# A change to a kernel

A Trainium2 kernel in raw Bass. Each change is traced through the code before it is run; then its result is given, and at the end why.

## The inputs

From the reference program:

~~~python
D_MODEL = 1024
BATCH = 1
SEQ = 256
DEPTH = 2
CHUNK = 64
D_MIX = D_MODEL
D_POOL = D_MIX // 2
POOL_WINDOWS = (2, 4, 8, 16)
N_POOL_GROUPS = len(POOL_WINDOWS)
POOL_GROUP = D_POOL // N_POOL_GROUPS
D_MLSTM = D_MIX - D_POOL
N_MLSTM_HEADS = 4
MLSTM_HEAD_DIM = D_MLSTM // N_MLSTM_HEADS
CONV_WIDTH = 4
D_IN = D_POOL + 4 * D_MLSTM + 2 * N_MLSTM_HEADS
D_FF_DENSE = ((8 * D_MODEL // 3 + 127) // 128) * 128
N_EXPERTS = 8
TOP_K = 2
D_FF_EXPERT = 7 * D_MODEL // 2
N_DENSE_LAYERS = (DEPTH + 1) // 2
N_MOE_LAYERS = DEPTH // 2
ALPHA = (2 * DEPTH) ** 0.25
BETA = (8 * DEPTH) ** -0.25
LN_EPS = 1e-5
kernel_name = "hybrid_pool_mlstm_moe_deepnorm"
_drawn_inputs = setup_inputs
def setup_inputs(seed: int = 0) -> dict:
    key = jax.random.key(seed)
    ks = jax.random.split(key, 24)
    f32 = jnp.float32
    H = N_MLSTM_HEADS
    nrm = lambda k, shape, scale: jax.random.normal(k, shape, f32) * scale
    x = nrm(ks[0], (BATCH, SEQ, D_MODEL), 1.0)
    w_in = nrm(ks[1], (DEPTH, D_MODEL, D_IN), D_MODEL ** -0.5)
    gate_bias0 = jnp.concatenate([jnp.zeros((H,), f32), jnp.linspace(3.0, 6.0, H, dtype=f32)])
    b_gates = gate_bias0[None, :] + nrm(ks[2], (DEPTH, 2 * H), 0.1)
    conv_w = nrm(ks[3], (DEPTH, CONV_WIDTH, 2 * D_MLSTM), CONV_WIDTH ** -0.5)
    conv_b = nrm(ks[4], (DEPTH, 2 * D_MLSTM), 0.02)
    pool_w = nrm(ks[5], (DEPTH, N_POOL_GROUPS, POOL_GROUP, POOL_GROUP), POOL_GROUP ** -0.5)
    pool_scale = 1.0 + nrm(ks[6], (DEPTH, D_POOL), 0.1)
    mlstm_g = 1.0 + nrm(ks[7], (DEPTH, D_MLSTM), 0.1)
    w_out = nrm(ks[8], (DEPTH, D_MIX, D_MODEL), BETA * D_MIX ** -0.5)
    ln1_g = 1.0 + nrm(ks[9], (DEPTH, D_MODEL), 0.05)
    ln1_b = nrm(ks[10], (DEPTH, D_MODEL), 0.02)
    ln2_g = 1.0 + nrm(ks[11], (DEPTH, D_MODEL), 0.05)
    ln2_b = nrm(ks[12], (DEPTH, D_MODEL), 0.02)
    wg_dense = nrm(ks[13], (N_DENSE_LAYERS, D_MODEL, D_FF_DENSE), D_MODEL ** -0.5)
    wu_dense = nrm(ks[14], (N_DENSE_LAYERS, D_MODEL, D_FF_DENSE), D_MODEL ** -0.5)
    wd_dense = nrm(ks[15], (N_DENSE_LAYERS, D_FF_DENSE, D_MODEL), BETA * D_FF_DENSE ** -0.5)
    w_router = nrm(ks[16], (N_MOE_LAYERS, D_MODEL, N_EXPERTS), D_MODEL ** -0.5)
    b_router = nrm(ks[17], (N_MOE_LAYERS, N_EXPERTS), 0.01)
    wg_exp = nrm(ks[18], (N_MOE_LAYERS, N_EXPERTS, D_MODEL, D_FF_EXPERT), D_MODEL ** -0.5)
    wu_exp = nrm(ks[19], (N_MOE_LAYERS, N_EXPERTS, D_MODEL, D_FF_EXPERT), D_MODEL ** -0.5)
    wd_exp = nrm(ks[20], (N_MOE_LAYERS, N_EXPERTS, D_FF_EXPERT, D_MODEL), BETA * D_FF_EXPERT ** -0.5)
    return {"x": x, "w_in": w_in, "b_gates": b_gates, "conv_w": conv_w, "conv_b": conv_b,
            "pool_w": pool_w, "pool_scale": pool_scale, "mlstm_g": mlstm_g, "w_out": w_out,
            "ln1_g": ln1_g, "ln1_b": ln1_b, "ln2_g": ln2_g, "ln2_b": ln2_b,
            "wg_dense": wg_dense, "wu_dense": wu_dense, "wd_dense": wd_dense,
            "w_router": w_router, "b_router": b_router,
            "wg_exp": wg_exp, "wu_exp": wu_exp, "wd_exp": wd_exp}
def setup_inputs(seed=0):
    import zlib
    import numpy as np
    out = dict(_drawn_inputs(seed))
    spreads = {}
    factors = {'conv_b': 8.0, 'b_router': 18.616}
    for name, (base, spread) in spreads.items():
        noise = np.random.default_rng([zlib.crc32(name.encode()), seed]).standard_normal(out[name].shape)
        drawn = base * np.exp(spread * noise) if base else spread * noise
        out[name] = __import__('jax').numpy.asarray(drawn.astype(out[name].dtype))
    for name, factor in factors.items():
        out[name] = (out[name] * factor).astype(out[name].dtype)
    return out
~~~

## The kernel

This version passes the check below. Parts that the changes do not touch are left out, as marked.

~~~python
from contextlib import ExitStack
import numpy as np
import concourse.bass as bass
from concourse import mybir
F32 = mybir.dt.float32
F32R = mybir.dt.float32r
I32 = mybir.dt.int32
ALU = mybir.AluOpType
ACT = mybir.ActivationFunctionType
AX_X = mybir.AxisListType.X
P = 128
T = 256
TT = T // P
D = 1024
DK = D // P
HALF = 512
LAYERS = 2
HEADS = 4
DH = 128
GROUPS = 4
TAPS = 4
PAD = TAPS - 1
D_POOL = 512
D_MLSTM = 512
GATE_COL = D_POOL + 4 * D_MLSTM
F_DENSE = 2816
F_EXP = 3584
E = 8
TOP_K = 2
FBLK = 512
DENSE_BLOCKS = -(-F_DENSE // FBLK)
EBLK = 1024
EXP_WIDTH = [EBLK, EBLK, EBLK, 512]
EXP_BLOCKS = len(EXP_WIDTH)
assert sum(EXP_WIDTH) == F_EXP
ALPHA = (2 * LAYERS) ** 0.25
EPS = 1e-5
QK_SCALE = DH ** -0.5
WIDE, NARROW = 128, 64
ITEM_CAP = [WIDE, NARROW, WIDE, NARROW, WIDE, NARROW, WIDE, NARROW]
ITEM_RANK = [0, 4, 1, 5, 2, 6, 3, 7]
MAX_OVER = 4
MAX_ITEMS = E + MAX_OVER
PAIRS = E // 2 - 1
UNIT = 2048
RAW = 6
RING = RAW + 3
SPLIT = 3
AHEAD = SPLIT - 1
MIXER_KINDS = [(k, h) for k in "qkvpo" for h in range(2)] + [("w", h) for h in range(4)]
MIXER_UNITS = len(MIXER_KINDS)
DENSE_CHUNKS = F_DENSE // P
DENSE_LAST = DENSE_CHUNKS - 4 * (DENSE_BLOCKS - 1)
assert DENSE_LAST == 2
ITEM_UNITS = 3 * F_EXP * D // (P * UNIT)
assert ITEM_UNITS % SPLIT == 0
def block_order(blocks):
    out = []
    for b in range(blocks):
        out += [("g", b), ("u", b)]
        if b:
            out.append(("d", b - 1))
    return out + [("d", blocks - 1)]
DENSE_ORDER = [(k, b, h) for k, b in block_order(DENSE_BLOCKS) for h in range(2 if b < DENSE_BLOCKS - 1 else 1)]
ITEM_ORDER = [(k, b, q) for k, b in block_order(EXP_BLOCKS) for q in range(EXP_WIDTH[b] * D // (P * UNIT))]
assert len(ITEM_ORDER) == ITEM_UNITS
DENSE_UNITS = len(DENSE_ORDER)
# ... lines 68 to 70 left out
def mixer_unit(l, kind, half):
    return MIXER_UNIT0[l] + MIXER_KINDS.index((kind, half))
def dense_unit(kind, b, half=0):
    return DENSE_UNIT0 + DENSE_ORDER.index((kind, b, half))
def dense_chunks(b):
    return min(4, DENSE_CHUNKS - 4 * b)
def last_unit(kind, b):
    return max(u for u, (k, n, _) in enumerate(ITEM_ORDER) if (k, n) == (kind, b))
GATE_END = {last_unit("g", b): b for b in range(EXP_BLOCKS)}
UP_END = {last_unit("u", b): b for b in range(EXP_BLOCKS)}
DOWN_START = {ITEM_ORDER.index(("d", b, 0)): b for b in range(EXP_BLOCKS)}
TURN = {10: 0, 20: 1, 32: 2, 38: 3}
SCATTER = {2: 0, 4: 1, 6: 2, 8: 3}
STEP_SLOTS, STEP_PICK = 16, 20
GATHER = {33: 0, 38: 1}
TAKE = {36: 0, 40: 1}
C_ID, C_TRI, C_ONES = 0, 128, 256
C_IOTA = C_ONES + T
C_LT = C_IOTA + P
C_INV = C_LT + E * E
C_CE = C_INV + GROUPS * 16
C_RANK = C_CE + E
C_CAP = C_RANK + E
C_BIG = C_CAP + E
C_SEL = C_BIG + E
C_END = C_SEL + HEADS * P
R_LN = {(1, "g"): 0, (1, "b"): 16, (2, "g"): 32, (2, "b"): 48}
R_CONVB, R_POOLS, R_MG, R_CONVW = 64, 80, 88, 96
class Steps:
    def __init__(self, eng, sem, base=0):
        self.eng, self.sem, self.base, self.n = eng, sem, base, 0
    def add(self, ins):
        ins.then_inc(self.sem, 1)
        self.n += 1
    def wait(self):
        self.eng.wait_ge(self.sem, self.base + self.n)
    def then(self, ins):
        self.add(ins)
        self.wait()
def build(nc, x, w_in, b_gates, conv_w, conv_b, pool_w, pool_scale, mlstm_g, w_out, ln1_g, ln1_b, ln2_g, ln2_b,
          wg_dense, wu_dense, wd_dense, w_router, b_router, wg_exp, wu_exp, wd_exp, consts, out):
    with ExitStack() as ctx:
        def sb(name, shape, dt=F32):
            return ctx.enter_context(nc.sbuf_tensor(name, shape, dt))
        def sem(name):
            return ctx.enter_context(nc.semaphore(name))
# ... lines 117 to 123 left out
        XG, EH = DK * P, (EBLK + 512) // P * P
        parts = sb("parts", [P, 2 * (XG + EH) + TT * P + P], F32R)
        ln_row = sb("ln_row", [P, 2, D])
        cst = sb("cst", [P, C_END])
# ... lines 128 to 138 left out
        ARENA = 9080
        arena = sb("arena", [P, ARENA])
        at = [0]
        def shaped(v, shape):
            if len(shape) == 1:
                return v
            names = "abcd"[:len(shape)]
            return v.rearrange(f"p ({' '.join(names)}) -> p {' '.join(names)}",
                               **{k: s for k, s in zip(names, shape)})
        def carve(shape, start=None):
            if start is not None:
                at[0] = start
            n = int(np.prod(shape))
            v = arena[:, at[0]:at[0] + n]
            at[0] += n
            assert at[0] <= ARENA
            return shaped(v, shape)
# ... lines 156 to 161 left out
        POOL_CONVS = (3, 6)
        DVE_CONVS = tuple(c for c in range(8) if c not in POOL_CONVS)
# ... lines 164 to 172 left out
        r_i, r_f, r_l, r_negm, r_m = (rows[0:HEADS, n, :] for n in range(5))
        y_hi, y_lo = (shaped(parts[:, n * 2048:(n + 1) * 2048], [8, T]) for n in range(2))
        cols = sb("cols", [P, 2, TT, HEADS])
        guard = sb("guard", [P, TT, HEADS])
# ... lines 177 to 182 left out
        dh = carve([2, T])
        dh_hi, dh_lo = (shaped(parts[:, n * 2048:(n + 1) * 2048], [2, 4, T]) for n in range(2))
        xt_hi, xt_lo = (x[:].rearrange("p k t -> p (k t)").rearrange("p (t d) -> p t d", t=TT) for x in (x_hi, x_lo))
        xg_hi, xg_lo = (shaped(parts[:, n * XG:(n + 1) * XG], [DK, P]) for n in range(2))
        fold = parts[:, XG:2 * XG]
        eh_hi, eh_lo = (shaped(parts[:, 2 * XG + n * EH:2 * XG + (n + 1) * EH], [EH // P, P]) for n in range(2))
        pick = shaped(parts[:, 2 * (XG + EH):2 * (XG + EH) + TT * P], [TT, P])
        shift = parts[:, 2 * (XG + EH) + TT * P:]
        esg = carve([EBLK], 2048)
        eh = carve([EBLK])
# ... lines 193 to 222 left out
        psum = ctx.enter_context(nc.psum_tensor("bank", [P, 8, HALF], F32))
        bank = [psum[:, n, :] for n in range(8)]
        ident = cst[:, C_ID:C_ID + P]
        tri = cst[:, C_TRI:C_TRI + P]
# ... lines 227 to 264 left out
        def par_col(name, layer, k):
            if name in R_LN:
                c = R_LN[name] + DK * layer + k
            elif name == "conv_b":
                c = R_CONVB + 8 * layer + k
            elif name == "pool_scale":
                c = R_POOLS + 4 * layer + k
            elif name == "mlstm_g":
                c = R_MG + 4 * layer + k
            else:
                c = R_CONVW + (layer * TAPS + name[1]) * 8 + k
            return par[:, c:c + 1]
        SUM_BANKS = [(0, 1), (4, 5)]
        TURN_BANKS = [(2, 3), (6, 7)]
        NORM = {1: (1, 0), 2: (2, 0), 3: (1, 1), 4: (2, 1)}
        Y_PARTS = [(slice(None), slice(0, 2)), (slice(None), slice(2, 4))] + \
                  [(slice(None), slice(GROUPS, 8), slice(t * P, (t + 1) * P)) for t in range(TT)]
        SCORE_BANKS = (5, 6, 7, 4)
        PV_BANKS = (7, 6)
        POOL_BANKS = (5, 2)
        GATHER_BANKS = ((3, 7), (2, 6))
        FIRST_BANKS = ((4, 6), (5, 7))
        TAIL_BANKS = (2, 3, 6, 7)
        GATE, UP = 2, 6
        def wide_bank(n, width, rows=P):
            return psum[0:rows, n:n + 2, :].rearrange("p a b -> p (a b)")[:, 0:width]
        def turned_fills(b):
            return min(2 * b + 2, 2 * EXP_BLOCKS - 1)
        FILLS = turned_fills(EXP_BLOCKS - 1)
        def rows_of(w, r0, n):
            return w[r0:r0 + n * P, :].rearrange("(k p) n -> p k n", p=P)
        def mixer_source(l, kind, half):
            if kind == "w":
                return rows_of(w_out[l], 2 * P * half, 2)
            c0 = {"p": 0, "q": D_POOL, "k": D_POOL + D_MLSTM, "v": D_POOL + 2 * D_MLSTM,
                  "o": D_POOL + 3 * D_MLSTM}[kind]
            return rows_of(w_in[l], 4 * P * half, 4)[:, :, c0:c0 + FBLK]
        def dense_source(kind, b, half):
            if kind == "d":
                return rows_of(wd_dense[0], b * FBLK + 2 * P * half, 2)
            w = wg_dense if kind == "g" else wu_dense
            if b == DENSE_BLOCKS - 1:
                return rows_of(w[0], 0, DK)[:, :, b * FBLK:]
            return rows_of(w[0], 4 * P * half, 4)[:, :, b * FBLK:(b + 1) * FBLK]
        def expert_source(kind, b, half, e):
            w = {"g": wg_exp, "u": wu_exp, "d": wd_exp}[kind][0, e].rearrange("(k p) n -> p k n", p=P)
            if kind == "d":
                k0 = EBLK // P * b + 2 * half
                return w[:, k0:k0 + 2, :]
            kn = UNIT // EXP_WIDTH[b]
            return w[:, kn * half:kn * (half + 1), b * EBLK:b * EBLK + EXP_WIDTH[b]]
        def parts_of(n, width):
            return tuple(w[:, n % SPLIT, :].rearrange("p (k n) -> p k n", n=width) for w in (w_hi, w_lo))
        def chunk_event(l, kind, c):
            if c == (TT if kind == "v" else 4) - 1:
                return unit_done, mixer_unit(l, kind, 1) + 1
            before = {"q": 0, "k": 3, "v": 6, "p": 7, "o": 10}[kind]
            return chunk_done, CHUNKS0[l] + before + c + 1
        def dense_event(c):
            b = c // 4
            if c % 4 == dense_chunks(b) - 1:
                return unit_done, dense_unit("u", b, 1 if b < DENSE_BLOCKS - 1 else 0) + 1
            return chunk_done, DENSE_CHUNKS0 + 3 * b + c % 4 + 1
        CHUNKS_MIXER = 3 + 3 + 1 + 3 + 3 + 3
        CHUNKS_DENSE = 3 * (DENSE_BLOCKS - 1) + (DENSE_LAST - 1) + 3
        CHUNKS0 = [0, CHUNKS_MIXER + CHUNKS_DENSE]
        DENSE_CHUNKS0 = CHUNKS_MIXER
        def sum_event(s, t, n):
            l = (s - 1) // 2
            if (t, n) == (TT - 1, 1):
                return unit_done, DENSE_UNIT0 + DENSE_UNITS if s == 2 else mixer_unit(l, "w", 3) + 1
            return chunk_done, (CHUNKS_MIXER + CHUNKS_DENSE if s == 2 else CHUNKS0[l] + CHUNKS_MIXER) - 3 + 2 * t + n + 1
        def xf_event(s, t, n):
            return (xf_act, xf_dve)[n], 4 * (TT * s + t + 1)
# ... lines 339 to 341 left out
        def slot(n):
            if n < MOE_UNIT0:
                return raw[:, n % RAW, :]
            u = (n - MOE_UNIT0) % ITEM_UNITS % RING
            return raw[:, (MOE_UNIT0 + u) % RAW, :] if u < RAW else spare[u - RAW]
        def landing(n, i=0):
            if n < MOE_UNIT0:
                return landed[n % RAW], 16 * (n // RAW + 1)
            j, u = divmod(n - MOE_UNIT0, ITEM_UNITS)
            per_item = len(range(u % RING, ITEM_UNITS, RING))
            return fetched[u % RING], (i + j) * (16 * per_item) + 16 * (u // RING + 1)
        block = ctx.enter_context(nc.Block())
        @block.sync
        def _(sp):
# ... lines 356 to 370 left out
            def load(n, src, i=0, first=False):
                k, c = src.shape[1], src.shape[2]
                slot_free(n, i, first)
                dst = slot(n).rearrange("p (k n) -> p k n", n=c)[:, 0:k, :]
                sp.dma_start(dst, src).then_inc(landing(n)[0], 16)
# ... lines 376 to 397 left out
            def item_loads(i, e, first=False):
                for u, (kind, b, half) in enumerate(ITEM_ORDER):
                    load(MOE_UNIT0 + u, expert_source(kind, b, half, e), i, first)
            item_loads(0, 0, first=True)
            sp.wait_ge(table_ready, 1)
            with sp.Fori(1, E) as i:
# ... lines 404 to 416 left out
            for n in range(2):
                c = slice(n * HALF, (n + 1) * HALF)
                sp.wait_ge(out_ready, n + 1)
                sp.dma_start(out_d[:, 1, c], tokens[:, 1, c]).then_inc(out_done, 16)
# ... lines 421 to 438 left out
            def load_ln(s):
                norm, l = NORM[s]
                for n, w in enumerate(((ln1_g, ln1_b), (ln2_g, ln2_b))[norm - 1]):
                    pool.dma_start(ln_row[:, n, :], w[l:l + 1, :].partition_broadcast(P)
                                   .rearrange("p a d -> p (a d)")).then_inc(ln_in, 16)
# ... lines 444 to 486 left out
            def masks(l):
                pool.wait_ge(decay_ready, HEADS * (l + 1))
                for c in (0, T):
                    blk = decay[:, :, c:c + P]
                    g.affine_select(out=blk, in_=blk, compare_op=ALU.is_ge, fill=0.0, base=0,
                                    pattern=[[0, HEADS], [1, P]], channel_multiplier=-1).then_inc(mask_ready, 1)
            def token_rows(s, tiles=range(TT)):
                pool.wait_ge(ln_in, 32 * s)
                for t in tiles:
                    pool.wait_ge(xhat_ready, TT * (s - 1) + t + 1)
                    st.then(g.tensor_tensor(tokens[:, t, :], work[:, t, :], ln_row[:, 0, :], ALU.mult))
                    g.tensor_tensor(tokens[:, t, :], tokens[:, t, :], ln_row[:, 1, :], ALU.add) \
                        .then_inc(tokens_ready, 1)
                if s < 4:
                    pool.wait_ge(tokens_ready, TT * s)
                    load_ln(s + 1)
# ... lines 503 to 514 left out
        def _(act):
# ... lines 516 to 518 left out
            def shift_rows():
                act.wait_ge(ident_in, 16)
                a.copy(shift[:, 0:NARROW], ident[:, P - NARROW:]).then_inc(shift_ready, 1)
            def round_hi(n, i=0):
                act.wait_ge(*landing(n, i))
                if n >= SPLIT:
                    act.wait_ge(unit_done, i * ITEM_UNITS + (n - SPLIT + 1))
                a.copy(w_hi[:, n % SPLIT, :], slot(n)).then_inc(hi_ready, 1)
            def ahead():
                round_hi(at_unit[0])
                at_unit[0] += 1
            def norm_std(s, t):
                act.wait_ge(var_ready, TT * (s - 1) + t + 1)
                a.activation(rstd[:, t, 0:1], mv[:, t, 1:2], ACT.Sqrt, bias=eps_col).then_inc(std_ready, 1)
            def turn(s):
                if s:
                    norm_std(s, 0)
                for t in range(TT):
                    act.wait_ge(turned, 2 * (TT * s + t) + 1)
                    if s == 1 and t == 0:
                        act.wait_ge(par_ready, 2)
                    for k in range(DK // 2):
                        src = bank[TURN_BANKS[t][0]][:, k * P:(k + 1) * P]
                        if s == 0:
                            a.copy(xf[:, t, k, :], src).then_inc(xf_act, 1)
                        else:
                            norm, l = NORM[s]
                            a.activation(xf[:, t, k, :], src, ACT.Identity, bias=par_col((norm, "b"), l, k),
                                         scale=par_col((norm, "g"), l, k)).then_inc(xf_act, 1)
                    if s and t == 0:
                        norm_std(s, 1)
                    if s < 3:
                        x_high(s, t, 0)
                if s < 3:
                    for t in range(TT):
                        x_high(s, t, 1)
            def x_high(s, t, n):
                act.wait_ge(*xf_event(s, t, n))
                a.copy(x_hi[:, 4 * n:4 * n + 4, t * P:(t + 1) * P], xf[:, t, 4 * n:4 * n + 4, :]) \
                    .then_inc(xhi_ready, 1)
# ... lines 559 to 569 left out
                def copies(kind, c0):
                    for c in range(4):
                        act.wait_ge(*chunk_event(l, kind, c))
                        a.copy(zqk[:, c0 + c, PAD:], bank[c][:, 0:T]).then_inc(zqk_ready, 1)
                def silu(c):
                    if c in POOL_CONVS:
                        n = POOL_CONVS.index(c)
                        act.wait_ge(convp_ready, 2 * l + n + 1)
                        acc = acc_pool[:, n, :]
                    else:
                        n = DVE_CONVS.index(c)
                        act.wait_ge(conv_ready, len(DVE_CONVS) * l + n + 1)
                        acc = conv_acc[:, n % 2, :]
                    a.activation(qkT[:, c, :], acc, ACT.Silu, bias=par_col("conv_b", l, c)) \
                        .then_inc(qk_ready, 1)
# ... lines 585 to 612 left out
                def y_round(at_y):
                    a.copy(y_hi[at_y], yT[at_y]).then_inc(yhi_ready, 1)
# ... lines 615 to 631 left out
                def silu(c):
                    act.wait_ge(*dense_event(c))
                    if c >= 2:
                        act.wait_ge(dh_ready, c - 1)
                    a.activation(dsg[:, c % 2, :], bank[(2, 3, 6, 7)[c % 4]][:, 0:T], ACT.Silu).then_inc(dsilu, 1)
                def hidden_hi(c):
                    act.wait_ge(dh_ready, c + 1)
                    if c % 4 == 0 and c >= 8:
                        act.wait_ge(unit_done, dense_unit("d", c // 4 - 2, 1) + 1)
                    a.copy(dh_hi[:, c // 4 % 2, c % 4, :], dh[:, c % 2, :]).then_inc(dhi_ready, 1)
# ... lines 642 to 662 left out
            def token_high(t):
                act.wait_ge(tokens_ready, TT * 2 + t + 1)
                a.copy(xt_hi[:, t, :], tokens[:, t, :]).then_inc(xthi_ready, 1)
# ... lines 666 to 671 left out
            def four(x, n):
                return x[:, 4 * n:4 * n + 4, :].rearrange("p k c -> p (k c)")
            def take(i, n, wide):
                hi, lo = GATHER_BANKS[n]
                act.wait_ge(gather_mm, 2 * i + n + 3)
                if wide:
                    a.copy(four(xg_lo, n), bank[lo])
                a.copy(four(xg_hi, n), bank[hi]).then_inc(xg_ready, 1)
            def gate_silu(i, b, rows):
                if b:
                    act.wait_ge(eh_ready, i * EXP_BLOCKS + b)
                w = EXP_WIDTH[b]
                a.activation(esg[0:rows, 0:w], wide_bank(GATE, w, rows), ACT.Silu).then_inc(esilu, 1)
            def slots(i):
                act.wait_ge(st_mm, i + 1)
                a.copy(scat[:], bank[4][:, 0:T]).then_inc(scat_ready, 1)
            def item_sums(i):
                act.wait_ge(unit_done, i * ITEM_UNITS + (MOE_UNIT0 + ITEM_UNITS))
                a.copy(y_sb[:], wide_bank(0, D)).then_inc(ysb_ready, 1)
# ... lines 691 to 711 left out
            def narrow_item(i, p, wide_next):
                for u in range(ITEM_UNITS):
                    round_hi(MOE_UNIT0 + u + AHEAD, i)
                    if u in GATE_END or u in UP_END:
                        act.wait_ge(unit_done, i * ITEM_UNITS + (MOE_UNIT0 + u + 1))
                        b, n = (GATE_END[u], GATE) if u in GATE_END else (UP_END[u], UP)
                        w = EXP_WIDTH[b]
                        c0 = HALF if n == UP and w == HALF else 0
                        if n == UP and w > HALF:
                            act.wait_ge(fold_mm, 2 * EXP_BLOCKS * p + 2 * b + 1)
                        elif n == GATE and b:
                            act.wait_ge(fold_mm, 2 * EXP_BLOCKS * p + 2 * b)
                        a.copy(fold[NARROW:, c0:c0 + w], psum[NARROW:, n:n + 2, :].rearrange("p a b -> p (a b)")[:, 0:w]) \
                            .then_inc(foldin_ready, 1)
                    if u - 1 in GATE_END:
# ... lines 727 to 744 left out
            for n in range(2):
                act.wait_ge(gather_mm, n + 1)
                a.copy(four(xg_hi, n), bank[FIRST_BANKS[n][0]]).then_inc(xg_ready, 1)
            wide_item(0, False, first=True)
            with act.Fori(0, PAIRS) as p:
                narrow_item(p * 2 + 1, p, True)
                wide_item(p * 2 + 2, False)
            narrow_item(E - 1, PAIRS, True)
            act.wait_ge(table_ready, 1)
            n_over = act.value_load(order_int[0:1, MAX_ITEMS:MAX_ITEMS + 1], min_val=0, max_val=MAX_OVER)
            with act.If(0 < n_over):
                with act.Fori(0, MAX_OVER) as j:
                    with act.If(j < n_over):
                        wide_item(j + E, True)
            for t in range(TT):
                norm_std(4, t)
        @block.vector
        def _(dve):
# ... lines 763 to 765 left out
            def subtract_lo(n, i=0):
                dve.wait_ge(hi_ready, i * ITEM_UNITS + (n + 1))
                v.tensor_tensor(w_lo[:, n % SPLIT, :], slot(n), w_hi[:, n % SPLIT, :].bitcast(F32),
                                ALU.subtract).then_inc(lo_ready, 1)
            def ahead():
                subtract_lo(at_unit[0])
                at_unit[0] += 1
            def turn(s):
                for t in range(TT):
                    dve.wait_ge(turned, 2 * (TT * s + t) + 2)
                    if s == 1 and t == 0:
                        dve.wait_ge(par_ready, 2)
                    for k in range(DK // 2, DK):
                        src = bank[TURN_BANKS[t][1]][:, (k - 4) * P:(k - 3) * P]
                        if s == 0:
                            v.tensor_copy(xf[:, t, k, :], src).then_inc(xf_dve, 1)
                        else:
                            norm, l = NORM[s]
                            v.tensor_scalar(xf[:, t, k, :], src, par_col((norm, "g"), l, k),
                                            par_col((norm, "b"), l, k), ALU.mult, ALU.add).then_inc(xf_dve, 1)
                if s < 3:
                    for n in range(2):
                        for t in range(TT):
                            dve.wait_ge(xhi_ready, 2 * TT * s + TT * n + t + 1)
                            at_x = (slice(None), slice(4 * n, 4 * n + 4), slice(t * P, (t + 1) * P))
                            v.tensor_tensor(x_lo[at_x], xf[:, t, 4 * n:4 * n + 4, :], x_hi[at_x].bitcast(F32),
                                            ALU.subtract).then_inc(xlo_ready, 1)
# ... lines 793 to 879 left out
                def pooled(n):
                    dve.wait_ge(pooly_mm, 2 * l + n + 1)
                    for g in range(2):
                        ins = v.tensor_scalar(yT[:, 2 * n + g, :], bank[POOL_BANKS[n]][:, g * T:(g + 1) * T],
                                              par_col("pool_scale", l, 2 * n + g), None, ALU.mult)
                        if g == 0:
                            st.add(ins)
                        else:
                            ins.then_inc(ypool_ready, 1)
                def y_low(n):
                    dve.wait_ge(yhi_ready, 4 * l + n + 1)
                    at_y = Y_PARTS[n]
                    v.tensor_tensor(y_lo[at_y], yT[at_y], y_hi[at_y].bitcast(F32), ALU.subtract) \
                        .then_inc(ylo_ready, 1)
# ... lines 894 to 937 left out
            def residual_half(s, t, n):
                c = slice(n * HALF, (n + 1) * HALF)
                dve.wait_ge(*sum_event(s, t, n))
                st.then(v.scalar_tensor_tensor(out=work[:, t, c], in0=tokens[:, t, c], scalar=ALPHA,
                                               in1=bank[SUM_BANKS[t][n]][:, :], op0=ALU.mult, op1=ALU.add))
                st.add(v.bn_stats(stats[:, t, n, :], work[:, t, c]))
            def normalise(s, t):
                st.wait()
                v.bn_aggr(mv[:, t, :], stats[:, t].rearrange("p a b -> p (a b)")).then_inc(var_ready, 1)
                dve.wait_ge(std_ready, TT * (s - 1) + t + 1)
                dve.wait_ge(var_ready, TT * (s - 1) + t + 1)
                st.then(v.reciprocal(rstd[:, t, 1:2], rstd[:, t, 0:1]))
                v.tensor_scalar(work[:, t, :], work[:, t, :], mv[:, t, 0:1], rstd[:, t, 1:2],
                                ALU.subtract, ALU.mult).then_inc(xhat_ready, 1)
            def dense():
                def mul(c):
                    dve.wait_ge(dsilu, c + 1)
                    if c >= 2:
                        dve.wait_ge(dlo_ready, c - 1)
                    v.tensor_tensor(dh[:, c % 2, :], dsg[:, c % 2, :], bank[(2, 3, 6, 7)[c % 4]][:, T:2 * T],
                                    ALU.mult).then_inc(dh_ready, 1)
                def hidden_lo(c):
                    dve.wait_ge(dhi_ready, c + 1)
                    v.tensor_tensor(dh_lo[:, c // 4 % 2, c % 4, :], dh[:, c % 2, :],
                                    dh_hi[:, c // 4 % 2, c % 4, :].bitcast(F32), ALU.subtract).then_inc(dlo_ready, 1)
# ... lines 963 to 971 left out
            def norm(s):
                if s > 1:
                    dve.wait_ge(tokens_ready, TT * (s - 1))
                for t in range(TT):
                    for n in range(2):
                        residual_half(s, t, n)
                    normalise(s, t)
                turn(s)
# ... lines 980 to 990 left out
            def token_low(t):
                dve.wait_ge(xthi_ready, t + 1)
                v.tensor_tensor(xt_lo[:, t, :], tokens[:, t, :], xt_hi[:, t, :].bitcast(F32),
                                ALU.subtract).then_inc(xtlo_ready, 1)
# ... lines 995 to 1025 left out
            def wide_picks(slot_of):
                for t in range(TT):
                    v.tensor_scalar(pick[:, t, :], iota, slot_of(t), None, ALU.is_equal).then_inc(pick_ready, 1)
            def wide_slots(slot_of, combine_of):
                for t in range(TT):
                    v.tensor_scalar(pickc[:, t, :], iota, slot_of(t), combine_of(t), ALU.is_equal, ALU.mult) \
                        .then_inc(pickc_ready, 1)
            def narrow_picks(slot_of):
                for t in range(TT):
                    v.tensor_scalar(pick[:, t, 0:NARROW], iota[:, 0:NARROW], slot_of(t), None, ALU.is_equal) \
                        .then_inc(pick_ready, 1)
            def narrow_slots(slot_of, combine_of):
                twice = iota[:, 0:NARROW].unsqueeze(1).to_broadcast([P, 2, NARROW])
                for t in range(TT):
                    v.tensor_scalar(pickc[:, t, :].rearrange("p (a c) -> p a c", a=2), twice, slot_of(t), combine_of(t),
                                    ALU.is_equal, ALU.mult).then_inc(pickc_ready, 1)
# ... lines 1042 to 1051 left out
            def each(x, n):
                return x.unsqueeze(1).to_broadcast([P, n, E])
# ... lines 1054 to 1108 left out
            def start_sums():
                st.then(v.tensor_scalar(work[:, :, :], tokens[:, :, :], ALPHA, None, ALU.mult))
                dve.sem_inc(tokens_free, 1)
            def build_pick(i, wide):
                dve.wait_ge(st_mm, i)
                v.tensor_copy(item_cur, item_tab[:, bass.ds(i, 1), :].rearrange("p a c -> p (a c)")) \
                    .then_inc(cur_ready, 1)
                dve.wait_ge(cur_ready, i)
                for picks in ((wide_picks, wide_slots) if wide else (narrow_picks, narrow_slots)):
                    if picks in (wide_picks, narrow_picks):
                        picks(lambda t: item_cur[:, t:t + 1])
                    else:
                        picks(lambda t: item_cur[:, t:t + 1], lambda t: item_cur[:, TT + t:TT + t + 1])
            def add_scattered(i, q, psum=bank[4]):
                t, n = divmod(q, 2)
                dve.wait_ge(scat_mm, 4 * i + q + 1)
                w = work[:, t, n * HALF:(n + 1) * HALF]
                v.tensor_tensor(w, w, psum[:, :], ALU.add).then_inc(acc_done, 1)
            def hidden(i, b, rows):
                dve.wait_ge(esilu, i * EXP_BLOCKS + (b + 1))
                w = EXP_WIDTH[b]
                v.tensor_tensor(eh[0:rows, 0:w], esg[0:rows, 0:w], wide_bank(UP, w, rows), ALU.mult) \
                    .then_inc(eh_ready, 1)
# ... lines 1132 to 1171 left out
                    if u - 1 in SCATTER:
                        add_scattered(i - 1, SCATTER[u - 1])
                    if u == STEP_PICK:
                        build_pick(i + 1, wide_next)
            start_sums()
            ahead()
            for n in range(2):
                if n:
                    ahead()
                dve.wait_ge(gather_mm, 2 + n + 1)
                v.tensor_copy(xg_lo[:, 4 * n:4 * n + 4, :].rearrange("p k c -> p (k c)"), bank[FIRST_BANKS[n][1]]) \
                    .then_inc(xgfirst_ready, 1)
            wide_item(0, False, first=True)
            with dve.Fori(0, PAIRS) as p:
                narrow_item(p * 2 + 1, p, True)
                wide_item(p * 2 + 2, False)
            narrow_item(E - 1, PAIRS, True)
            dve.wait_ge(table_ready, 1)
            n_over = dve.value_load(order_int[0:1, MAX_ITEMS:MAX_ITEMS + 1], min_val=0, max_val=MAX_OVER)
            with dve.If(0 < n_over):
                with dve.Fori(0, MAX_OVER) as j:
                    with dve.If(j < n_over):
                        wide_item(j + E, True)
            for t in range(TT):
                for n in range(2):
                    q = 2 * t + n
                    add_scattered(n_over + (E - 1), q, bank[TAIL_BANKS[q]])
                    dve.wait_ge(acc_done, 4 * (n_over + (E - 1)) + (q + 1))
                    st.add(v.bn_stats(stats[:, t, n, :], work[:, t, n * HALF:(n + 1) * HALF]))
                normalise(4, t)
            dve.wait_ge(ln_in, 32 * 4)
            dve.wait_ge(xhat_ready, TT * 4)
            for n in range(2):
                c = slice(n * HALF, (n + 1) * HALF)
                st.then(v.tensor_tensor(work[:, 1, c], work[:, 1, c], ln_row[:, 0, c], ALU.mult))
                v.tensor_tensor(tokens[:, 1, c], work[:, 1, c], ln_row[:, 1, c], ALU.add).then_inc(out_ready, 1)
        @block.tensor
        def _(pe):
            mm = nc.tensor.matmul
            tr = nc.tensor.transpose
            def arrived(n, i=0):
                pe.wait_ge(lo_ready, i * ITEM_UNITS + (n + 1))
            def product(psum, left, right, first, last):
                mm(psum, left[0], right[0], start=first, stop=False)
                mm(psum, left[0], right[1], start=False, stop=False)
                return mm(psum, left[1], right[0], start=False, stop=last)
            def logits(t, ks):
                for k in ks:
                    pe.wait_ge(*xf_event(3, t, k // 4))
                    last = mm(bank[0][:, t * E:(t + 1) * E], xf[:, t, k, :], rout_w[:, k, :],
                              start=k == 0, stop=k == DK - 1)
                return last
            def turn(s, tiles=range(TT)):
                for t in tiles:
                    if s == 0:
                        pe.wait_ge(x_in[t], 16)
                    else:
                        pe.wait_ge(xhat_ready, TT * (s - 1) + t + 1)
                    src = tokens if s == 0 else work
                    for k in range(DK):
                        last = tr(bank[TURN_BANKS[t][k // 4]][:, (k % 4) * P:(k % 4 + 1) * P],
                                  src[:, t, k * P:(k + 1) * P], ident)
                        if k % 4 == 3:
                            last.then_inc(turned, 1)
            def x_parts(k, c=slice(None)):
                return x_hi[:, k, c], x_lo[:, k, c]
            def first_product(psum, hi, lo, s):
                pe.wait_ge(xhi_ready, 2 * TT * s + TT)
                for k in range(4):
                    mm(psum, hi[:, k, :], x_hi[:, k, :], start=k == 0, stop=False)
                    mm(psum, lo[:, k, :], x_hi[:, k, :], start=False, stop=False)
                pe.wait_ge(xlo_ready, 2 * TT * s + TT)
                for k in range(4):
                    mm(psum, hi[:, k, :], x_lo[:, k, :], start=False, stop=False)
            def mixer(l):
                def chunks(kind, half, free=None):
                    arrived(mixer_unit(l, kind, half))
                    hi, lo = parts_of(mixer_unit(l, kind, half), FBLK)
                    for c in range(4):
                        if half == 0 and free is not None:
                            pe.wait_ge(*free(c))
                        if kind == "q" and half == 0 and c == 0:
                            first_product(bank[c][:, 0:T], hi[:, :, 0:P], lo[:, :, 0:P], 2 * l)
                            continue
                        for kk in range(4):
                            w = (slice(None), kk, slice(c * P, (c + 1) * P))
                            last = product(bank[c][:, 0:T], (hi[w], lo[w]), x_parts(4 * half + kk),
                                           half == 0 and kk == 0, half == 1 and kk == 3)
                        if c == 3:
                            last.then_inc(unit_done, 1)
                        elif half == 1:
                            last.then_inc(chunk_done, 1)
                def gates():
                    if l == 0:
                        pe.wait_ge(gatew_ready, 2)
                    for n in range(2):
                        pe.wait_ge(*xf_event(2 * l, TT - 1, n))
                    for t in range(TT):
                        for k in range(DK):
                            last = mm(bank[6][0:32 + HEADS, t * P:(t + 1) * P], gate_w[:, l, k, :], xf[:, t, k, :],
                                      start=k == 0, stop=k == DK - 1)
                    last.then_inc(gates_mm, 1)
                if l == 0:
                    gates()
                chunks("q", 0)
                if l:
                    gates()
                else:
                    pe.wait_ge(par_in, 16 * 8)
                    tr(bank[4][:, 0:96], par_rows, ident[0:96, 0:96]).then_inc(par_turned, 1)
                    tr(bank[5][:, 0:64], par_rows2, ident[0:64, 0:64]).then_inc(par_turned, 1)
                pe.wait_ge(xlo_ready, 2 * TT * (2 * l + 1))
                chunks("q", 1)
                chunks("k", 0, lambda c: (zqk_ready, 8 * l + c + 1))
                chunks("k", 1)
                if l == 0:
                    pe.wait_ge(par_ready, 2)
                for half in range(2):
                    n = mixer_unit(l, "v", half)
                    arrived(n)
# ... lines 1292 to 1307 left out
                for h in range(HEADS):
                    if h == 2:
                        pe.wait_ge(v_ready, TT * l + 1)
                    last = mm(bank[(7, 4)[h // 2]][:, (h % 2) * T:(h % 2 + 1) * T],
                              cst[0:HEADS, C_SEL + h * P:C_SEL + (h + 1) * P], r_negm, start=True, stop=True)
                    if h % 2:
                        last.then_inc(bcast_mm, 1)
# ... lines 1315 to 1320 left out
                for h, n in enumerate(SCORE_BANKS):
                    mm(bank[n][:, 0:T], qkT[:, HEADS + h, 0:P], qkT[:, h, :], start=True, stop=True)
                    mm(bank[n][:, T:T + P], qkT[:, HEADS + h, P:T], qkT[:, h, P:T], start=True, stop=True) \
                        .then_inc(score_mm, 1)
                chunks("o", 0, lambda c: (u_ready, GROUPS * l + c + 1))
# ... lines 1326 to 1328 left out
                for t in range(TT):
                    for h in range(HEADS):
                        for w, s in wts[t][h]:
                            mm(bank[4][:, t * HEADS + h:t * HEADS + h + 1], w, ones[:, 0:1],
                               start=s == 0, stop=s == t)
                for t in range(TT):
                    for h in range(HEADS):
                        for w, s in wts[t][h]:
                            last = mm(bank[PV_BANKS[t]][:, h * DH:(h + 1) * DH], w, v_sb[:, s, h * DH:(h + 1) * DH],
                                      start=s == 0, stop=s == t)
                    last.then_inc(pv_mm, 1)
                pe.wait_ge(poolw_in, 16 * (l + 1))
                def pool_maps(n):
                    for g in range(2):
                        pe.wait_ge(pool_ready, GROUPS * l + 2 * n + g + 1)
                        last = mm(bank[POOL_BANKS[n]][:, g * T:(g + 1) * T], pool_ws[:, 2 * n + g, :],
                                  ubuf[:, 2 * n + g, 16:], start=True, stop=True)
                    last.then_inc(pooly_mm, 1)
                pool_maps(0)
# ... lines 1348 to 1350 left out
                def project(units, t):
                    for half in range(2):
                        for q in units:
                            w = parts_of(mixer_unit(l, "w", q), D)
                            for kk in range(2):
                                y = (slice(None), 2 * q + kk, slice(t * P, (t + 1) * P))
                                r = (slice(None), kk, slice(half * HALF, (half + 1) * HALF))
                                last = product(bank[SUM_BANKS[t][half]][:, :], (y_hi[y], y_lo[y]),
                                               (w[0][r], w[1][r]), q == 0 and kk == 0, q == 3 and kk == 1)
# ... lines 1360 to 1382 left out
            def dense():
# ... lines 1384 to 1393 left out
                                pe.wait_ge(xlo_ready, 2 * TT * 2)
                            ks = range(DK) if whole else range(4 * half, 4 * half + 4)
                            for j in range(n):
                                c = 4 * b + j
                                if kind == "g" and half == 0 and c >= 4:
                                    pe.wait_ge(dh_ready, c - 3)
                                if unit == DENSE_UNIT0 and j == 0:
                                    first_product(bank[2][:, cols_], hi[:, :, 0:P], lo[:, :, 0:P], 1)
                                    continue
                                for kk, k in enumerate(ks):
                                    w = (slice(None), kk, slice(j * P, (j + 1) * P))
                                    last = product(bank[(2, 3, 6, 7)[c % 4]][:, cols_], (hi[w], lo[w]), x_parts(k),
                                                   k == 0, k == DK - 1)
                                if j == n - 1:
                                    last.then_inc(unit_done, 1)
                                elif kind == "u" and (whole or half == 1):
                                    last.then_inc(chunk_done, 1)
                def down(pieces):
                    b = pieces[-1][0]
                    pe.wait_ge(dlo_ready, 4 * b + dense_chunks(b))
                    arrived(dense_unit("d", *pieces[-1]))
                    for t in range(TT):
                        for n in range(2):
                            for b, half in pieces:
                                w = parts_of(dense_unit("d", b, half), D)
                                for jj in range(2):
                                    j = 2 * half + jj
                                    y = (slice(None), b % 2, j, slice(t * P, (t + 1) * P))
                                    r = (slice(None), jj, slice(n * HALF, (n + 1) * HALF))
                                    last = product(bank[SUM_BANKS[t][n]][:, :], (dh_hi[y], dh_lo[y]),
                                                   (w[0][r], w[1][r]), b == 0 and j == 0,
                                                   b == DENSE_BLOCKS - 1 and jj == 1)
                                if (t, n) == (TT - 1, 1):
                                    last.then_inc(unit_done, 1)
                                elif b == DENSE_BLOCKS - 1:
                                    last.then_inc(chunk_done, 1)
                for b in range(DENSE_BLOCKS):
                    gate_up(b)
                    if b:
                        down([(b - 1, 0)])
                        if b < DENSE_BLOCKS - 1:
                            down([(b - 1, 1)])
                down([(DENSE_BLOCKS - 2, 1), (DENSE_BLOCKS - 1, 0)])
            pe.wait_ge(ident_in, 16)
            turn(0)
            mixer(0)
            turn(1)
            dense()
            turn(2)
            mixer(1)
            pe.wait_ge(router_in, 32)
            turn(3, [0])
            logits(0, range(0, 4))
            turn(3, [1])
            logits(0, range(4, DK))
            logits(1, range(DK)).then_inc(logit_mm, 1)
            pe.wait_ge(chosen_ready, 1)
            mm(bank[0][:, 2 * E:3 * E], tri, chosen[:, 0, :], start=True, stop=True)
            mm(bank[0][:, 3 * E:4 * E], ones, chosen[:, 0, :], start=True, stop=False)
            mm(bank[0][:, 3 * E:4 * E], tri, chosen[:, 1, :], start=False, stop=True).then_inc(pos_mm, 1)
            def gather_half(parts_, n, psum, width, c0):
                for k in range(4 * n, 4 * n + 4):
                    at_c = (k % 4) * P + c0
                    for t in range(TT):
                        last = mm(psum[:, at_c:at_c + width], parts_[:, t, k * P:(k + 1) * P], pick[:, t, 0:width],
                                  start=t == 0, stop=t == TT - 1)
                return last
            def gather(i, n, wide):
                hi, lo = GATHER_BANKS[n]
                if n == 0:
                    pe.wait_ge(pick_ready, 2 * i + 2)
                if wide:
                    gather_half(xt_hi, n, bank[hi], P, 0)
                    gather_half(xt_lo, n, bank[lo], P, 0).then_inc(gather_mm, 1)
                else:
                    gather_half(xt_hi, n, bank[hi], NARROW, 0)
                    gather_half(xt_lo, n, bank[hi], NARROW, NARROW).then_inc(gather_mm, 1)
            def scatter(i, q, psum=bank[4]):
                t, n = divmod(q, 2)
                if q == 0:
                    pe.wait_ge(ysb_ready, i + 1)
                    pe.wait_ge(scat_ready, i + 1)
                elif psum is bank[4]:
                    pe.wait_ge(acc_done, 4 * i + q)
                mm(psum, scat[:, t * P:(t + 1) * P], y_sb[:, n * HALF:(n + 1) * HALF],
                   start=True, stop=True).then_inc(scat_mm, 1)
            def one_pass(psum, left, right, first, last):
                mm(psum, left, right[0], start=first, stop=False)
                return mm(psum, left, right[1], start=False, stop=last)
            def unit(i, u, first, times, tokens_of, hidden_of):
                kind, b, q = ITEM_ORDER[u]
                n = MOE_UNIT0 + u
                if u == 0:
                    pe.wait_ge(xg_ready, 2 * i + 2)
                    if first:
                        pe.wait_ge(xgfirst_ready, 2)
                elif kind == "g" and q == 0:
                    pe.wait_ge(esilu, i * EXP_BLOCKS + b)
                elif kind == "u" and q == 0 and b:
                    pe.wait_ge(eh_ready, i * EXP_BLOCKS + b)
                arrived(n, i)
                if kind == "d":
                    w = parts_of(n, D)
                    if q == 0:
                        pe.wait_ge(elo_ready, i * FILLS + turned_fills(b))
                        if b == 0 and not first:
                            pe.wait_ge(ysb_ready, i)
                        if b == 0 and first:
                            pe.wait_ge(count_ready, 1)
                    for hw in range(2):
                        for jj in range(2):
                            j = (8 if b == EXP_BLOCKS - 1 else 0) + 2 * q + jj
                            r = (slice(None), jj, slice(hw * HALF, (hw + 1) * HALF))
                            last = times(bank[hw], hidden_of(j), (w[0][r], w[1][r]), b == 0 and q == 0 and jj == 0,
                                         b == EXP_BLOCKS - 1 and q == 1 and jj == 1)
                else:
# ... lines 1510 to 1512 left out
                    for kk in range(kn):
                        k = kn * q + kk
                        for hf in range(width // HALF):
                            r = (slice(None), kk, slice(hf * HALF, (hf + 1) * HALF))
                            last = times(bank[(GATE if kind == "g" else UP) + hf], tokens_of(k), (w[0][r], w[1][r]),
                                         k == 0, k == DK - 1)
                last.then_inc(unit_done, 1)
            def slots(i):
                pe.wait_ge(pickc_ready, 2 * i + 2)
                for t in range(TT):
                    last = tr(bank[4][:, t * P:(t + 1) * P], pickc[:, t, :], ident)
                last.then_inc(st_mm, 1)
            def wide_item(i, wide_next, first=False):
                for u in range(ITEM_UNITS):
                    unit(i, u, first, product, lambda k: (xg_hi[:, k, :], xg_lo[:, k, :]),
                         lambda j: (eh_hi[:, j, :], eh_lo[:, j, :]))
                    if first and u == 1:
                        mm(bank[0][:, 4 * E:5 * E], ones, chosen[:, 0, :], start=True, stop=False)
                        mm(bank[0][:, 4 * E:5 * E], ones, chosen[:, 1, :], start=False, stop=True) \
                            .then_inc(count_mm, 1)
                    if u in TURN or u - 1 in TURN and TURN[u - 1] < EXP_BLOCKS - 1:
# ... lines 1534 to 1549 left out
            def narrow_item(i, p, wide_next):
                for u in range(ITEM_UNITS):
                    unit(i, u, False, one_pass, lambda k: xg_hi[:, k, :], lambda j: eh_hi[:, j, :])
                    if u - 1 in GATE_END or u - 1 in UP_END:
                        b, up = (GATE_END[u - 1], 0) if u - 1 in GATE_END else (UP_END[u - 1], 1)
                        w = EXP_WIDTH[b]
                        c0 = HALF if up and w == HALF else 0
                        pe.wait_ge(foldin_ready, 2 * EXP_BLOCKS * p + (2 * b + up + 1))
                        for hf in range(w // HALF):
                            last = mm(bank[(GATE, UP)[up] + hf], shift, fold[:, c0 + hf * HALF:c0 + (hf + 1) * HALF],
                                      start=False, stop=True, skip_group_check=True)
                        last.then_inc(fold_mm, 1)
                    if u in TURN:
# ... lines 1563 to 1583 left out
            for n in range(2):
                gather_half(xt_lo, n, bank[FIRST_BANKS[n][1]], P, 0).then_inc(gather_mm, 1)
            wide_item(0, False, first=True)
            with pe.Fori(0, PAIRS) as p:
                narrow_item(p * 2 + 1, p, True)
                wide_item(p * 2 + 2, False)
            narrow_item(E - 1, PAIRS, True)
            pe.wait_ge(table_ready, 1)
            n_over = pe.value_load(order_int[0:1, MAX_ITEMS:MAX_ITEMS + 1], min_val=0, max_val=MAX_OVER)
            with pe.If(0 < n_over):
                with pe.Fori(0, MAX_OVER) as j:
                    with pe.If(j < n_over):
                        wide_item(j + E, True)
            last_item = n_over + (E - 1)
            pe.wait_ge(xg_ready, 2 * last_item + 4)
# ... lines 1599 to 1616 left out
_INS = ["x", "w_in", "b_gates", "conv_w", "conv_b", "pool_w", "pool_scale", "mlstm_g", "w_out", "ln1_g", "ln1_b",
        "ln2_g", "ln2_b", "wg_dense", "wu_dense", "wd_dense", "w_router", "b_router", "wg_exp", "wu_exp", "wd_exp"]
def kernel(**inputs):
# ... lines 1620 to 1623 left out
    for name in _INS:
        a = np.ascontiguousarray(inputs[name])
        arrays[f"in_{name}"] = a
        args.append(nc.dram_tensor(f"in_{name}", a.shape, mybir.dt.from_np(a.dtype), kind="ExternalInput").ap())
    c = constant_table()
    arrays["consts"] = c
    args.append(nc.dram_tensor("consts", c.shape, F32, kind="ExternalInput").ap())
    out = nc.dram_tensor("out", (1, T, D), F32, kind="ExternalOutput").ap()
# ... lines 1632 to 1635 left out
~~~

## The check

Each version is built for the chip and then run in the instruction-level simulator with its race detector on. The run must end, and the outputs must be finite and agree with the reference within bounds. A version can fail by a data race, a semaphore race, a deadlock, NaN or inf, wrong values, a read of memory that it has not written, or a refusal by the build. The simulator fills memory that was never written with NaN and refuses most reads of bytes that still belong to an earlier tile. The race detector takes semaphore waits and drains, with what follows from them, as order. Queue order serves between TensorE's matmuls and transposes, except in the row-tile case below; on another engine it does not order a compute instruction's write after an earlier compute instruction's read, whatever the distance. It also counts as data races, when nothing orders them, two engines on one PSUM bank and 32-partition quadrant, reads included; two matmuls from different row tiles of one tiling mode into one bank and quadrant; and two Pool instructions in which different Q7 cores both read or both write the same 16 partitions, the cores being counted from each operand's start partition. A wait on an engine's compute instruction covers its earlier compute instructions. Most reads of SBUF or PSUM bytes last written under another tensor's name are refused, padding included.

## Change 1, to the kernel above

~~~diff
--- before.py
+++ after.py
@@ -1221,11 +1221,16 @@
                     last = mm(bank[0][:, t * E:(t + 1) * E], xf[:, t, k, :], rout_w[:, k, :],
                               start=k == 0, stop=k == DK - 1)
                 return last
+            def keep_busy(n, psum):
+                for _ in range(n):
+                    mm(psum, parts[:, 0:P], parts[:, HALF:2 * HALF], start=True, stop=True)
             def turn(s, tiles=range(TT)):
                 for t in tiles:
                     if s == 0:
                         pe.wait_ge(x_in[t], 16)
                     else:
+                        if s < 3:
+                            keep_busy(10 if t == 0 else 2, bank[TURN_BANKS[t][0]])
                         pe.wait_ge(xhat_ready, TT * (s - 1) + t + 1)
                     src = tokens if s == 0 else work
                     for k in range(DK):
@@ -1236,6 +1241,8 @@
             def x_parts(k, c=slice(None)):
                 return x_hi[:, k, c], x_lo[:, k, c]
             def first_product(psum, hi, lo, s):
+                if s:
+                    keep_busy(7, bank[0])
                 pe.wait_ge(xhi_ready, 2 * TT * s + TT)
                 for k in range(4):
                     mm(psum, hi[:, k, :], x_hi[:, k, :], start=k == 0, stop=False)
@@ -1443,14 +1450,17 @@
             mixer(1)
             pe.wait_ge(router_in, 32)
             turn(3, [0])
+            keep_busy(5, bank[4])
             logits(0, range(0, 4))
             turn(3, [1])
             logits(0, range(4, DK))
             logits(1, range(DK)).then_inc(logit_mm, 1)
+            keep_busy(10, bank[4])
             pe.wait_ge(chosen_ready, 1)
             mm(bank[0][:, 2 * E:3 * E], tri, chosen[:, 0, :], start=True, stop=True)
             mm(bank[0][:, 3 * E:4 * E], ones, chosen[:, 0, :], start=True, stop=False)
             mm(bank[0][:, 3 * E:4 * E], tri, chosen[:, 1, :], start=False, stop=True).then_inc(pos_mm, 1)
+            keep_busy(6, bank[1])
             def gather_half(parts_, n, psum, width, c0):
                 for k in range(4 * n, 4 * n + 4):
                     at_c = (k % 4) * P + c0
~~~

### Trace

1. The hunks, in order.
   - `keep_busy(n, psum)`: n matmuls, stationary `parts[:, 0:P]`, moving `parts[:, HALF:2 * HALF]`, output a whole bank, `start=True, stop=True`. It has no wait and no increment.
   - `turn(s)` for s = 1, 2: before the `xhat_ready` wait, 10 into bank 2 (t=0) and 2 into bank 6 (t=1).
   - `first_product` for s = 1, 2: 7 into bank 0, before the `xhi_ready` wait.
   - After `turn(3, [0])`: 5 into bank 4. After the logits: 10 into bank 4. After `pos_mm`: 6 into bank 1.

2. Are the operands legal? `parts` is F32R in SBUF on 128 partitions. The stationary is 128x128, the moving 128x512, and the output is 512 fp32, exactly one 2 KiB bank. Both operands have the dtype that the other products use. Legal.

3. Who writes columns 0:128 and 512:1024 of `parts` before the first read? The first call is in `turn(1)`, since s=0 skips it. `y_hi` is `parts[:, 0:2048]` as [8, T]: columns 0:128 are chunk 0, and 512:1024 are chunks 2 and 3. `y_round` writes these under the name `parts`, and `project` needs them as `y_hi[y]`. Part of `project` and its waits is left out, but its products already consume those chunks before `turn(1)`. Initialised.

4. Can ACT overwrite `parts` during the dummy reads? The next writer in layer 0 is `hidden_hi(0)`, which waits on `dh_ready` 1. That follows `mul(0)`, then `dsilu` 1, then `dense_event(0)`, which PE raises after the dummies. For the `turn(2)` calls, the next writes are layer 1's `y_hi`; the pool part comes through `pooled`, which waits on `pooly_mm` from a later PE instruction. At the end, `take` and the first copies wait on `gather_mm`, raised later still. A wait on PE's instruction covers its earlier ones, so these reads are ordered.

5. Banks 2 and 6 in `turn(1)`: bank 2 was read by `pooled(1)`, bank 6 held PV for t=1. Both feed `yT`, then `y_hi`/`y_lo`, which `project` uses, so their readers precede. In `turn(2)`, the last `down` waits `dlo_ready` 4*5+2 = 22, so every `mul` and the `silu` before it has finished with banks 2, 3, 6 and 7. Closed.

6. Bank 0 in `first_product`: it is `SUM_BANKS[0][0]`, read by `residual_half(s, 0, 0)`. PE has passed `xhat_ready` 2 for s=1 and 4 for s=2, both tiles normalised. The real accumulation in it later begins with a start flag. Harmless.

7. Bank 4 after `turn(3, [0])`: is its last reader finished? `SUM_BANKS = [(0, 1), (4, 5)]`, so bank 4 is tile 1, half 0, holding layer 1's projection. `turn(3, [0])` waits only `xhat_ready` 2*2+0+1 = 5. DVE's `norm` runs both `residual_half(s, t, n)` calls then `normalise(s, t)` for t=0, and only then goes to t=1. The fifth increment is `normalise(3, 0)`'s last instruction, so `residual_half(3, 1, 0)`, with `in1=bank[SUM_BANKS[t][n]]`, comes after it on DVE.

8. Does some wait between hold PE? `keep_busy(5, bank[4])` follows the eight transposes directly; the `xf_event` waits are inside `logits`, after it. DVE's wait for that read is `sum_event(3, 1, 0)`, already raised by `project`. Nothing orders the two. PE's five writes overlap the very sums DVE still has to read, at all four quadrants. The Trainium skill's PSUM page says TensorE writing while VectorE reads one bank and quadrant collides. The value is lost as well: `start=True` overwrites the sum with a product of `y_hi` pieces, so tile 1 would go wrong if it got that far.

9. The remaining calls. The second bank 4 call follows `turn(3, [1])`, which waits `xhat_ready` 6, past both residuals. Bank 1 is tile 0's, read before `xhat_ready` 5. Neither adds a fault.

10. The call site of `norm(3)` is not printed, but `norm`, `residual_half` and `normalise` are, and give this order. The forecast is a data race on PSUM bank 4 between PE's dummy matmuls and DVE's tile 1 residual read; wrong values would be its consequence and are met later than the detector's report.

Verdict before the run: it fails with a data race (chance of passing: 4 in 100).

### Result

The version failed with a data race.

~~~text
PsumBankConflict: PSUM bank conflict (core 0): PE WRITE(bank) and the earlier DVE READ(bank) both use PSUM bank 4, partitions 0-31, and nothing orders them: the earlier instruction is DVE instruction #382 and engine PE is only synchronized with DVE instructions through #381.
Prior Instruction I-3751 : DVE TensorScalarPtr wait:S[chunk_done]>=51 out=[dt.float32@work_set+1024:[[2048, 128], [1, 512]]] in=[dt.float32@tokens_set+1024:[[2048, 128], [1, 512]], 1.4142135623730951, dt.float32@bank_set+2048:[[4096, 128], [1, 512]]] op0=AluOpType.mult reverse0=False op1=AluOpType.add reverse1=False apply_transpose=False is_tensor_scalar_addr=False is_scalar_tensor_tensor=True is_tensor_tensor_scan=False negate_second_output=False  update:S[steps]++1
Current Instruction I-7776 :  PE Matmult out=[dt.float32@bank_set+2048:[[4096, 128], [1, 512]]] in=[dt.float32r@parts_set+512:[[5504, 128], [1, 512]], dt.float32r@parts_set:[[5504, 128], [1, 128]]] start_tensor_calc=True stop_tensor_calc=True tile_size=(128, 128) tile_position=(0, 0) 
~~~

## Trying a fix

Steps 7 and 8 found it: DVE #382 is `residual_half(3, 1, 0)`, its `chunk_done` 51 being `sum_event(3, 1, 0)`, and #381 ends `normalise(3, 0)`. I-7776 comes from `keep_busy(5, bank[4])`. These dummies need a bank whose last reader precedes `xhat_ready` 5; bank 1 qualifies.

~~~diff
--- before.py
+++ after.py
@@ -1451,5 +1451,5 @@
             pe.wait_ge(router_in, 32)
             turn(3, [0])
-            keep_busy(5, bank[4])
+            keep_busy(5, bank[1])
             logits(0, range(0, 4))
             turn(3, [1])
~~~

Bank 1 holds tile 0's second half. `residual_half(3, 0, 1)` reads it before the fifth `xhat_ready`, which PE has awaited, so its sum is already spent. The ten later writes to bank 4 follow `xhat_ready` 6. No count or space changes. The remaining risk is a left-out reader of bank 1 or bank 4 during routing, or of `parts` being rewritten there; the printed routing products use bank 0. Chance of passing: 91 in 100.

The patched version passed the check.

The run confirms that bank 1 was free at that point and that the other `keep_busy` calls, the ten into bank 4 included, raise no report; the patched version was not run on a chip. The patch cures the fault: it adds no wait and keeps all five matmuls in place. It gives up only the choice of bank. Putting the five after `turn(3, [1])` would also do, at the cost of their position.

## Why change 1 failed

The rule comes from the PSUM page of the Trainium skill: two engines on one bank and quadrant at once raise `PSUM_COLLISION`, and colliding reads return wrong data. Before the change, on the printed lines, PE next wrote bank 4 only after `turn(3, [1])`, whose wait for `xhat_ready` 6 lies past both reads of tile 1. A chip would be harmed whenever the two overlap, or when PE's start-flagged write lands before the read.

The trace in hindsight. Steps 7 and 8 decided it, and both hold on the missing order. Step 8 goes too far in "The value is lost as well": the message lists the DVE read as the earlier instruction, so loss is possible on some schedules, not certain. The recounts of 22, 5 and 6 hold. The patched version settles the doubts of steps 2 to 6 and 9 for the checker, since it keeps every other `keep_busy` call. Step 3 leaned partly on the unseen waits of `project`.

To carry over. When filler matmuls are put after a per-tile wait, find the last access by another engine to the chosen PSUM bank and check that this wait, or another one before the fillers, covers it. A count raised at the end of tile 0 covers what its engine did up to there, not the read of tile 1 that follows.
